# A change to a kernel

A Trainium2 kernel in raw Bass. Each change is traced through the code before it is run; then its result is given, and at the end why.

## The inputs

From the reference program:

~~~python
D_MODEL = 1024
BATCH = 1
SEQ = 256
DEPTH = 2
GROUP_HEADS = 4
HEAD_DIM = 64
GROUP_WIDTH = GROUP_HEADS * HEAD_DIM
N_GROUPS = 4
D_MIX = N_GROUPS * GROUP_WIDTH
BLOCK = 128
RET_CHUNK = 128
MLA_Q_RANK = 256
MLA_KV_RANK = 128
MLA_NOPE = 64
MLA_ROPE = 32
MLA_V = 64
ROPE_BASE = 10000.0
FORGET_BIAS_INIT = 4.0
PEER_HEADS = 8
PEER_KEYS = 128
PEER_EXPERTS = PEER_KEYS * PEER_KEYS
PEER_HALF = 128
PEER_QDIM = 2 * PEER_HALF
PEER_TOPK = 16
PEER_CHUNK = 128
EPS = 1e-6
IN_SPLITS = (GROUP_WIDTH,) * 4 + (GROUP_WIDTH,) * 3 + (GROUP_HEADS,) + (GROUP_WIDTH,) * 3 + (MLA_Q_RANK, MLA_KV_RANK, MLA_ROPE)
D_IN = sum(IN_SPLITS)
kernel_name = 'hybrid_ret_fox_sb_mla_peer'
_drawn_inputs = setup_inputs
def setup_inputs(seed: int = 0) -> dict:
    key = jax.random.key(seed)
    ks = jax.random.split(key, 16)
    f32 = jnp.float32
    def normal(k, shape, scale):
        return jax.random.normal(k, shape, f32) * scale
    def gain(k, shape):
        return 1.0 + 0.02 * jax.random.normal(k, shape, f32)
    return {
        'x': normal(ks[0], (BATCH, SEQ, D_MODEL), 1.0),
        'norm_mix': gain(ks[1], (DEPTH, D_MODEL)),
        'w_in': normal(ks[2], (DEPTH, D_MODEL, D_IN), D_MODEL ** -0.5),
        'b_forget': FORGET_BIAS_INIT + 0.5 * jax.random.normal(ks[3], (DEPTH, GROUP_HEADS), f32),
        'norm_cq': gain(ks[4], (DEPTH, MLA_Q_RANK)),
        'norm_ckv': gain(ks[5], (DEPTH, MLA_KV_RANK)),
        'w_uq': normal(ks[6], (DEPTH, MLA_Q_RANK, GROUP_HEADS * (MLA_NOPE + MLA_ROPE)), MLA_Q_RANK ** -0.5),
        'w_ukv': normal(ks[7], (DEPTH, MLA_KV_RANK, GROUP_HEADS * (MLA_NOPE + MLA_V)), MLA_KV_RANK ** -0.5),
        'head_gain': gain(ks[8], (DEPTH, D_MIX)),
        'w_out': normal(ks[9], (DEPTH, D_MIX, D_MODEL), D_MIX ** -0.5),
        'norm_ffn': gain(ks[10], (DEPTH, D_MODEL)),
        'w_query': normal(ks[11], (DEPTH, D_MODEL, PEER_HEADS * PEER_QDIM), D_MODEL ** -0.5),
        'sub_keys': normal(ks[12], (DEPTH, PEER_HEADS, 2, PEER_KEYS, PEER_HALF), PEER_HALF ** -0.5),
        'expert_u': normal(ks[13], (DEPTH, PEER_EXPERTS, D_MODEL), D_MODEL ** -0.5),
        'expert_v': normal(ks[14], (DEPTH, PEER_EXPERTS, D_MODEL), PEER_HEADS ** -0.5),
        'norm_final': gain(ks[15], (D_MODEL,)),
    }
def setup_inputs(seed=0):
    import zlib
    import numpy as np
    out = dict(_drawn_inputs(seed))
    spreads = {}
    factors = {'norm_cq': 3.09, 'norm_final': 2.886}
    for name, (base, spread) in spreads.items():
        noise = np.random.default_rng([zlib.crc32(name.encode()), seed]).standard_normal(out[name].shape)
        drawn = base * np.exp(spread * noise) if base else spread * noise
        out[name] = __import__('jax').numpy.asarray(drawn.astype(out[name].dtype))
    for name, factor in factors.items():
        out[name] = (out[name] * factor).astype(out[name].dtype)
    return out
~~~

## The kernel

This version passes the check below. Parts that the changes do not touch are left out, as marked.

~~~python
from contextlib import ExitStack
import numpy as np
import concourse.bass as bass
from concourse import mybir
F32 = mybir.dt.float32
F32R = mybir.dt.float32r
U32 = mybir.dt.uint32
ACT = mybir.ActivationFunctionType
ALU = mybir.AluOpType
AX_X = mybir.AxisListType.X
P = 128
D_MODEL = 1024
SEQ = 256
# ... lines 14 to 21 left out
PEER_HEADS = 8
PEER_KEYS = 128
TOPK = 16
EPS = 1e-6
ROPE_BASE = 10000.0
SCALE = HEAD_DIM ** -0.5
SCALE_MLA = MLA_QK ** -0.5
T = SEQ // P
# ... lines 30 to 35 stand in the diff
PAIRS = CHUNKS // 2
BLK = 3 * P
# ... lines 38 to 44 stand in the diff
    i = np.arange(P, dtype=np.float32)
    k, q = i[:, None], i[None, :]
    tri_ge = (k >= q).astype(np.float32)
# ... lines 48 to 76 left out
def hybrid_ret_fox_sb_mla_peer(nc, x, stream, gains, small, mixer_consts, fixed_consts, gain_final, out):
    with ExitStack() as ctx:
        def sb(name, shape, dt=F32):
            return ctx.enter_context(nc.sbuf_tensor(name, shape, dt))
        class Count:
            def __init__(self, name, per, first=0):
                self.sem, self.per, self.first = ctx.enter_context(nc.semaphore(name)), per, first
            def at(self, l, n):
                return l * self.per + (self.first + n)
        raw = sb("raw", [P, 4, CHUNK])
# ... lines 87 to 93 stand in the diff
        picked = sb("picked", [P, 3, T, PEER_HEADS * TOPK])
        ss = sb("ss", [P, 2, T])
# ... lines 96 to 106 stand in the diff
        rank_f = sb("rank_f", [P, 2, TOPK])
        match = sb("match", [P, 2, TOPK * TOPK])
# ... lines 109 to 120 stand in the diff
            assert used[0] <= E_TILES * SEQ, used[0]
            return arena[:, used[0] - n:used[0]]
        xn = carve(T * D_MODEL).rearrange("p (t d) -> p t d", t=T)
        wt = [carve(HEADS * BLK).rearrange("p (h n) -> p h n", h=HEADS) for _ in range(4)]
        consts = carve(MIXER_CONST_COLS)
        at, c = 0, {}
# ... lines 127 to 137 left out
        fs_t = carve(8 * SEQ).rearrange("p (j s) -> p j s", s=SEQ)
# ... lines 139 to 159 left out
        kd_t = ret_t
        ya = arena[:, c_at:c_at + 4 * T * GROUP_WIDTH].rearrange("p (g n) -> p g n", g=4)
        ysq = fs_t.rearrange("p j s -> p (j s)").rearrange("p (g n) -> p g n", g=4)
# ... lines 163 to 169 stand in the diff
        work = [ctx.enter_context(nc.psum_tensor(f"work{i}", [P, 512], F32)) for i in range(4)]
        raw_in = [Count(f"raw_in{i}", 16 * PAIRS // 2) for i in range(2)]
        head_in = Count("head_in", CHUNKS)
        rest_in = Count("rest_in", CHUNKS, 2)
# ... lines 174 to 180 stand in the diff
        x_ready = Count("x_ready", 1, 1)
        x_mid = Count("x_mid", 1)
        std_ready = Count("std_ready", 2)
# ... lines 184 to 226 left out
        hss_ready = Count("hss_ready", 1)
        hstd_ready = Count("hstd_ready", 1)
        score_out = Count("score_out", 8)
# ... lines 230 to 240 stand in the diff
        w_head_in = Count("w_head_in", E_TILES)
        w_rest_in = Count("w_rest_in", E_TILES, 2)
        out_done = Count("out_done", 0)
        act_step = Count("act_step", ACT_STEPS)
        dve_step = Count("dve_step", DVE_STEPS)
        route_step = Count("route_step", UNITS * ROUTE_STEPS)
# ... lines 247 to 254 left out
        def after_register_wait(eng):
            eng.sem_inc(passed, 1)
        block = ctx.enter_context(nc.Block())
        @block.sync
        def _(sp):
# ... lines 260 to 263 left out
            with sp.Fori(1, DEPTH * PAIRS // 2) as k:
                for slot in range(2):
                    sp.wait_ge(rest_in.sem, 4 * k + (2 * slot + rest_in.first - 2))
# ... lines 267 to 270 left out
        def _(pool):
            pool.dma_start(fixed[:], fixed_consts).then_inc(fixed_in.sem, 16)
            pool.dma_start(xs[:], x).then_inc(x_in.sem, 16)
            with pool.Fori(0, DEPTH) as l:
# ... lines 275 to 279 left out
            pool.dma_start(arena[:, 0:D_MODEL], gain_final.to_broadcast([P, D_MODEL])).then_inc(fixed_in.sem, 16)
        @block.tensor
        def _(pe):
            mm = nc.tensor.matmul
# ... lines 284 to 306 stand in the diff
                        mm(acc[2 * t + n][:], a_head(t), head[:, s, n * 512:(n + 1) * 512], start=first, stop=False)
                for t in range(T):
# ... lines 309 to 314 stand in the diff
                        ins = mm(acc[2 * t + n][:], a_head(t), rest[:, s, n * 512:(n + 1) * 512], start=False, stop=last)
                ins.then_inc(chunk_done.sem, 1)
            def wide(l, c0):
                for kt in range(KT):
                    wide_chunk(l, c0 + kt, kt % 2, lambda t: act_head[:, kt, t * P:(t + 1) * P],
                               lambda t: act_rest[:, kt, t * P:(t + 1) * P], kt == 0, kt == KT - 1)
            def turn(l, use):
                pe.wait_ge(xn_ready.sem, xn_ready.at(l, use + 1))
                for kt in range(KT):
                    for t in range(T):
                        ins = pe.transpose(work[kt // 2][:, (kt % 2) * SEQ + t * P:(kt % 2) * SEQ + (t + 1) * P],
                                           xn[:, t, kt * P:(kt + 1) * P], ident)
                    if kt % 2:
                        ins.then_inc(turned.sem, 1)
                pe.wait_ge(act_rest_in.sem, act_rest_in.at(l, 4 * use + 4))
            def keys_by_queries(o, k_t, q_t):
                mm(o[:, 0:SEQ], k_t[:, 0:P], q_t, start=True, stop=True)
                return mm(o[:, SEQ:BLK], k_t[:, P:SEQ], q_t[:, P:SEQ], start=True, stop=True)
            def weighted(g, w, v):
                for h in range(HEADS):
                    o = acc[g][:, h * HEAD_DIM:(h + 1) * HEAD_DIM]
                    mm(o, w[:, h, 0:P], v(0, h), start=True, stop=True)
                    o = acc[g][:, GROUP_WIDTH + h * HEAD_DIM:GROUP_WIDTH + (h + 1) * HEAD_DIM]
                    mm(o, w[:, h, P:SEQ], v(0, h), start=True, stop=False)
                    ins = mm(o, w[:, h, SEQ:BLK], v(1, h), start=False, stop=True)
                ins.then_inc(o_out.sem, 1)
            def rows(h):
                return slice((h % 2) * HEAD_DIM, (h % 2 + 1) * HEAD_DIM)
            with pe.Fori(0, DEPTH) as l:
                pe.wait_ge(x_ready.sem, x_ready.at(l, 0))
# ... lines 345 to 350 stand in the diff
                pe.wait_ge(bank_free.sem, bank_free.at(l, 4))
                for j in range(4):
                    for t in range(T):
                        ins = pe.transpose(work[j // 2][:, (j % 2) * SEQ + t * P:(j % 2) * SEQ + (t + 1) * P],
# ... lines 355 to 357 left out
                for h in range(HEADS):
                    keys_by_queries(work[h], ret_t[rows(h), 2 + h // 2, :], ret_t[rows(h), h // 2, :])\
# ... lines 360 to 375 left out
                mm(acc[0][:, HEADS:2 * HEADS], c["ones"], lf[:, 0, 0, :], start=False, stop=True).then_inc(fcum_out.sem, 1)
# ... lines 377 to 393 left out
                for h in range(HEADS):
                    mm(work[h][:, 0:BLK], c["tri_ge"], za[:, h, :], start=True, stop=False)
                    mm(work[h][:, P:SEQ], c["ones"], za[:, h, SEQ:BLK], start=False, stop=True).then_inc(cum_out.sem, 1)
# ... lines 397 to 413 left out
                def turn_weights(base):
                    for h in range(HEADS):
                        pe.wait_ge(soft_exp.sem, soft_exp.at(l, base + h + 1))
                        for j in range(3):
                            ins = pe.transpose(work[h][:, j * P:(j + 1) * P], soft[:, h, j * P:(j + 1) * P], ident)
# ... lines 419 to 424 left out
                for h in range(HEADS):
                    pe.wait_ge(soft_t_ready.sem, soft_t_ready.at(l, h + 1))
                    mm(work[h][:, 0:P], qd_t[0:MLA_QK, h, 0:P], kd_t[0:MLA_QK, h, 0:P], start=True, stop=True)
                    mm(work[h][:, P:BLK], qd_t[0:MLA_QK, h, P:SEQ], kd_t[0:MLA_QK, h, :], start=True, stop=True)\
# ... lines 429 to 432 left out
                weighted(3, wt[3], lambda t, h: mla_v[:, t, h, :])
                turn(l, 1)
# ... lines 435 to 442 stand in the diff
                        if t:
                            pe.wait_ge(score_in.sem, score_in.at(l, m4 + 1))
                        for m in range(4):
                            ins = mm(work[m4][:, m * P:(m + 1) * P], query_t[:, 4 * m4 + m, t * P:(t + 1) * P],
                                     keys_t[:, 4 * m4 + m, :], start=True, stop=True)
# ... lines 448 to 483 stand in the diff
                act.wait_ge(rest_in.sem, rest_in.at(l, cj - 1))
                nc.scalar.copy(head[:, slot, :], raw[:, raw_slot, :]).then_inc(head_in.sem, 1)
            def ahead(l, c0, n, j0=0):
                for j in range(j0, j0 + n):
                    split_head(l, c0 + (j + 2), j % 2, (j + 2) % 4)
# ... lines 489 to 493 left out
            def act_heads(l, use, g0):
                for b in range(4):
                    act.wait_ge(turned.sem, turned.at(l, 4 * use + b + 1))
                    for kt in (2 * b, 2 * b + 1):
                        ins = nc.scalar.activation(act_head[:, kt, :], work[b][:, (kt % 2) * SEQ:(kt % 2 + 1) * SEQ],
                                                   ACT.Copy, scale=gain[:, g0 + kt:g0 + kt + 1])
# ... lines 500 to 508 left out
            def weights_t(l, base, dst):
                for h in range(HEADS):
                    act.wait_ge(soft_turned.sem, soft_turned.at(l, base + h + 1))
                    nc.scalar.copy(dst[:, h, :], work[h][:, 0:BLK]).then_inc(soft_t_ready.sem, 1)
            eps = EPS
            with act.Fori(0, DEPTH) as l:
# ... lines 515 to 521 left out
                ahead(l, C_WIDE1, 8)
                act.wait_ge(chunk_done.sem, chunk_done.at(l, C_TALL))
                for t in range(T):
                    nc.scalar.copy(rv[:, t, :], acc[2 * t + 1][:, 0:GROUP_WIDTH])
                for t in range(T):
                    ins = nc.scalar.activation(rg[:, t, :], acc[2 * t + 1][:, GROUP_WIDTH:512], ACT.Silu)
                ins.then_inc(rv_ready.sem, 1)
# ... lines 529 to 535 stand in the diff
                for b in range(2):
                    ins = nc.scalar.copy(ret_t[:, 2 * b:2 * b + 2, :], work[b][:].rearrange("p (j s) -> p j s", s=SEQ))
                ins.then_inc(ret_t_ready.sem, 1)
                act.wait_ge(chunk_done.sem, chunk_done.at(l, C_OUT))
                for n in range(2):
                    ins = nc.scalar.copy(g2[:, 0, n * 512:(n + 1) * 512], acc[n][:])
# ... lines 542 to 544 left out
                for a, (c0, n) in enumerate(((CQ, MLA_Q_RANK), (CKV, MLA_KV_RANK))):
                    for t in range(T):
                        step(nc.scalar.activation(scratch[:, 0:n], g2[:, t, c0:c0 + n], ACT.Square,
# ... lines 548 to 551 left out
                for h in range(HEADS):
                    act.wait_ge(sc_out.sem, sc_out.at(l, h + 1))
                    nc.scalar.activation(zs[:, h, :], work[h][:, 0:BLK], ACT.Copy, scale=SCALE).then_inc(zs_ready.sem, 1)
# ... lines 555 to 577 left out
                for a, dst in enumerate((qd_t, kd_t)):
                    for b in range(2):
                        ins = nc.scalar.copy(dst[0:MLA_QK, 2 * b:2 * b + 2, :],
# ... lines 581 to 591 left out
                act_heads(l, 1, G_HEAD)
                ahead(l, C_OUT, 8)
# ... lines 594 to 604 stand in the diff
                        act.wait_ge(score_out.sem, score_out.at(l, 4 * t + m4 + 1))
# ... lines 606 to 635 stand in the diff
            act.wait_ge(x_ready.sem, DEPTH + 1)
            for t in range(T):
                nc.scalar.activation(arena[:, (2 + t) * D_MODEL:(3 + t) * D_MODEL], xs[:, t, :], ACT.Square,
                                     accum_out=ss[:, 0, t:t + 1]).then_inc(act_step.sem, 1)
            act.wait_ge(act_step.sem, DEPTH * ACT_STEPS + 2)
# ... lines 641 to 646 left out
        def _(dve):
            tt, ts = nc.vector.tensor_tensor, nc.vector.tensor_scalar
            dve.sem_inc(rest_in.sem, 2)
            dve.sem_inc(unit_done.sem, 1)
            dve.sem_inc(gate_used.sem, 2)
            dve.sem_inc(w_rest_in.sem, 2)
            dve.wait_ge(x_in.sem, 16)
            dve.sem_inc(x_ready.sem, 1)
            def split_rest(l, cj, slot, raw_slot):
                dve.wait_ge(head_in.sem, head_in.at(l, cj + 1))
                dve.wait_ge(chunk_done.sem, chunk_done.at(l, cj - 1))
                tt(rest[:, slot, :], raw[:, raw_slot, :], head[:, slot, :].bitcast(F32), ALU.subtract)\
# ... lines 659 to 665 stand in the diff
                for t in range(T):
                    ins = ts(xn[:, t, :], xs[:, t, :], ss[:, 1, t:t + 1], None, ALU.mult)
                ins.then_inc(xn_ready.sem, 1)
            def act_rests(l, use, g0):
                for b in range(4):
                    dve.wait_ge(act_head_in.sem, act_head_in.at(l, 4 * use + b + 1))
                    for kt in (2 * b, 2 * b + 1):
                        ins = nc.vector.scalar_tensor_tensor(
                            out=act_rest[:, kt, :], in0=work[b][:, (kt % 2) * SEQ:(kt % 2 + 1) * SEQ],
                            scalar=gain[:, g0 + kt:g0 + kt + 1], in1=act_head[:, kt, :].bitcast(F32),
                            op0=ALU.mult, op1=ALU.subtract)
                    ins.then_inc(act_rest_in.sem, 1)
            def rope(dst, src, table, heads, half, tmp, step):
                n = 2 * half
# ... lines 680 to 682 left out
                tt(a, src, cos[:, None, :].to_broadcast([P, heads, n]), ALU.mult)
                tt(b[:, :, 0:half], src[:, :, half:n], sin[:, None, 0:half].to_broadcast([P, heads, half]), ALU.mult)
                step(tt(b[:, :, half:n], src[:, :, 0:half], sin[:, None, half:n].to_broadcast([P, heads, half]), ALU.mult))
                ins = tt(dst, a, b, ALU.add)
# ... lines 687 to 690 left out
            def weights_max(l, base, n, scale, step):
                for h in range(HEADS):
# ... lines 693 to 695 left out
                    step(tt(soft[:, h, :], work[h][:, 0:BLK], c["causal"], ALU.add))
                    nc.vector.reduce_max(mx[:, 2 * n, 0, h:h + 1], soft[:, h, 0:P], AX_X)
                    step(nc.vector.reduce_max(mx[:, 2 * n, 1, h:h + 1], soft[:, h, P:BLK], AX_X))
                    ts(mx[:, 2 * n + 1, :, h], mx[:, 2 * n, :, h], -scale, None, ALU.mult).then_inc(soft_max.sem, 1)
# ... lines 700 to 707 stand in the diff
                dve.wait_ge(small_in.sem, small_in.at(l, 48))
                for t in range(T):
                    ahead(l, C_TALL, 2, 2 * t)
# ... lines 711 to 716 left out
                ahead(l, C_TALL, 4, 4)
                ahead(l, C_WIDE2, 8)
                dve.wait_ge(chunk_done.sem, chunk_done.at(l, C_OUT))
# ... lines 720 to 724 left out
                tt(lf[:, 0, :, :], g2[:, :, FF:FF + HEADS],
                   gain[:, None, G_BF:G_BF + HEADS].to_broadcast([P, T, HEADS]), ALU.add).then_inc(ff_ready.sem, 1)
# ... lines 727 to 733 left out
                for h in range(HEADS):
                    dve.wait_ge(sa_out.sem, sa_out.at(l, h + 1))
                    tt(wt[0][:, h, :], work[h][:, 0:BLK], decay[:, h, :], ALU.mult).then_inc(wa_ready.sem, 1)
# ... lines 737 to 743 left out
                nc.vector.scalar_tensor_tensor(out=lf[:, 0, :, :], in0=lf[:, 0, :, :], scalar=0.0, in1=lf[:, 1, :, :],
                                               op0=ALU.min, op1=ALU.subtract).then_inc(ls_ready.sem, 1)
# ... lines 746 to 749 left out
                ts(fc[:, :, 8 + HEADS:16], cum, -1.0 / SCALE, None, ALU.mult).then_inc(fc_ready.sem, 1)
# ... lines 751 to 759 left out
                tt(za[:, :, :], za[:, :, :], strict, ALU.mult).then_inc(sp_ready.sem, 1)
# ... lines 761 to 769 left out
                for h in range(HEADS):
                    dve.wait_ge(cum_out.sem, cum_out.at(l, h + 1))
                    tt(zs[:, h, :], zs[:, h, :], work[h][:, 0:BLK], ALU.subtract).then_inc(logw_ready.sem, 1)
                weights_max(l, 0, 0, SCALE, step)
                dve.wait_ge(ew_ready.sem, ew_ready.at(l, 1))
                tt(wt[2][:, :, :], za[:, :, :], strict, ALU.mult).then_inc(wc_ready.sem, 1)
# ... lines 776 to 797 left out
                for g in range(4):
                    ins = tt(xn[:, :, g * GROUP_WIDTH:(g + 1) * GROUP_WIDTH].rearrange("p t (h d) -> p t h d", d=HEAD_DIM),
                             ya[:, g, :].rearrange("p (t h d) -> p t h d", t=T, d=HEAD_DIM),
                             hss[:, 1, 8 * g:8 * g + 8].rearrange("p (t h) -> p t h", t=T)[:, :, :, None]
                             .to_broadcast([P, T, HEADS, HEAD_DIM]), ALU.mult)
                step(ins)
                tt(xn[:, :, 0:GROUP_WIDTH], xn[:, :, 0:GROUP_WIDTH], rg[:, :, :], ALU.mult).then_inc(xn_ready.sem, 1)
                act_rests(l, 1, G_HEAD)
                ahead(l, C_OUT, 8)
                def add_residual(done):
                    dve.wait_ge(chunk_done.sem, chunk_done.at(l, done))
                    for t in range(T):
                        for n in range(2):
                            x_part = xs[:, t, n * 512:(n + 1) * 512]
                            ins = tt(x_part, x_part, acc[2 * t + n][:], ALU.add)
                    return ins
                add_residual(C_QUERY).then_inc(x_mid.sem, 1)
# ... lines 815 to 919 stand in the diff
            nc.vector.reciprocal(ss[:, 1, :], ss[:, 1, :]).then_inc(dve_step.sem, 1)
            dve.wait_ge(dve_step.sem, DEPTH * DVE_STEPS + 1)
            dve.wait_ge(fixed_in.sem, 32)
            for t in range(T):
                ins = nc.vector.scalar_tensor_tensor(out=xs[:, t, :], in0=xs[:, t, :], scalar=ss[:, 1, t:t + 1],
                                                     in1=arena[:, 0:D_MODEL], op0=ALU.mult, op1=ALU.mult)
            ins.then_inc(rot_ready.sem, 1)
def stream_layout(w_in, w_out, w_query, expert_u, expert_v):
# ... lines 928 to 933 left out
    def tall(m):
        return m.reshape(KT, P, -1, P).transpose(2, 1, 0, 3).reshape(-1, P, CHUNK)
    second = np.concatenate([fv, sv, cq, ckv, kr, ff], 1)
    second = np.pad(second, ((0, 0), (0, D_MODEL - second.shape[1])))
# ... lines 938 to 975 left out
~~~

## The check

Each version is built for the chip and then run in the instruction-level simulator with its race detector on. The run must end, and the outputs must be finite and agree with the reference within bounds. A version can fail by a data race, a semaphore race, a deadlock, NaN or inf, wrong values, a read of memory that it has not written, or a refusal by the build. The simulator fills memory that was never written with NaN and refuses most reads of bytes that still belong to an earlier tile. The race detector takes semaphore waits and drains, with what follows from them, as order. Queue order serves between TensorE's matmuls and transposes, except in the row-tile case below; on another engine it does not order a compute instruction's write after an earlier compute instruction's read, whatever the distance. It also counts as data races, when nothing orders them, two engines on one PSUM bank and 32-partition quadrant, reads included; two matmuls from different row tiles of one tiling mode into one bank and quadrant; and two Pool instructions in which different Q7 cores both read or both write the same 16 partitions, the cores being counted from each operand's start partition. A wait on an engine's compute instruction covers its earlier compute instructions. Most reads of SBUF or PSUM bytes last written under another tensor's name are refused, padding included.

## Change 1, to the kernel above

~~~diff
--- before.py
+++ after.py
@@ -30,6 +30,7 @@
 KT = D_MODEL // P
 CHUNK = KT * P
 E_TILES = PEER_KEYS
+HALF = E_TILES // 2
 C_WIDE1, C_TALL, C_WIDE2, C_OUT, C_QUERY, C_U = 0, 8, 16, 24, 32, 48
 C_V = C_U + E_TILES
 CHUNKS = C_V + E_TILES
@@ -38,7 +39,7 @@
 FV, SV, CQ, CKV, KR, FF = 0, 256, 512, 768, 896, 928
 NEG_BIG = -1e30
 NEG_OUT = -3.0e38
-ACT_STEPS, DVE_STEPS, ROUTE_STEPS = 12, 43, 19
+ACT_STEPS, DVE_STEPS, ROUTE_STEPS = 12, 41, 16
 G_MIX, G_HEAD, G_FFN, G_CQ, G_CKV, G_BF, GAINS = 0, 8, 16, 24, 26, 27, 31
 W_UQ, W_UKV, W_KEYS, SMALL = 0, 768, 1280, 1280 + 16 * PEER_KEYS
 def constants():
@@ -87,7 +88,7 @@
         head = sb("head", [P, 2, CHUNK], F32R)
         rest = sb("rest", [P, 2, CHUNK], F32R)
         xs = sb("xs", [P, T, D_MODEL])
-        arena = sb("arena", [P, (E_TILES + 1) * SEQ])
+        arena = sb("arena", [P, E_TILES * SEQ])
         gain = sb("gain", [P, GAINS])
         fixed = sb("fixed", [P, 2 * P])
         ident, iota = fixed[:, 0:P], fixed[:, P:2 * P]
@@ -96,11 +97,15 @@
         css = sb("css", [P, 2, 2, T])
         hss = sb("hss", [P, 2, 32])
         gs = sb("gs", [P, 2, T, PEER_HEADS])
+        picked_t = sb("picked_t", [P, 3, SEQ])
+        hot1 = sb("hot1", [P, 2, 4, HALF])
+        hot2 = sb("hot2", [P, 2, 4, P])
         top_v = sb("top_v", [P, 2, TOPK])
         top_i = sb("top_i", [P, 2, TOPK], U32)
         top_f = sb("top_f", [P, 2, TOPK])
-        left = sb("left", [P, TOPK * TOPK])
+        left = sb("left", [P, 2, P])
         cand = sb("cand", [P, TOPK * TOPK])
+        stage = sb("stage", [P, 2, P])
         best_v = sb("best_v", [P, TOPK])
         best_i = sb("best_i", [P, TOPK], U32)
         rank_i = sb("rank_i", [P, 2, TOPK], U32)
@@ -109,12 +114,8 @@
         with nc.sbuf_tensor("act_head", [P, KT, SEQ], F32R) as act_head, \
                 nc.sbuf_tensor("act_rest", [P, KT, SEQ], F32R) as act_rest:
             pass
-        picked_t = sb("picked_t", [P, 3, SEQ])
-        hot1 = sb("hot1", [P, 8, P])
-        hot2 = sb("hot2", [P, 8, P])
         w_head = sb("w_head", [P, 2, SEQ], F32R)
         w_rest = sb("w_rest", [P, 2, SEQ], F32R)
-        sb("rest_of_act", [P, 256])
         used = [0]
         def carve(n):
             used[0] += n
@@ -163,7 +164,7 @@
         query_t = arena[:, T * D_MODEL:T * D_MODEL + 16 * SEQ].rearrange("p (m s) -> p m s", s=SEQ)
         assert 16 * SEQ <= 4 * HEADS * BLK
         acts = arena[:, 0:E_TILES * SEQ].rearrange("p (i s) -> p i s", s=SEQ)
-        SCORE_SLOT = E_TILES + 1 - T * PEER_HEADS
+        SCORE_SLOT = E_TILES - T * PEER_HEADS
         def scores(unit):
             return arena[:, bass.ds((unit + SCORE_SLOT) * SEQ, SEQ)]
         acc = [ctx.enter_context(nc.psum_tensor(f"acc{i}", [P, 512], F32)) for i in range(4)]
@@ -174,7 +175,7 @@
         head_free = Count("head_free", CHUNKS, 2)
         chunk_done = Count("chunk_done", CHUNKS, 2)
         TALLS = 4 + 8 + E_TILES // 2
-        bank_free = Count("bank_free", TALLS, 4)
+        bank_free = Count("bank_free", TALLS, 2)
         fixed_in = Count("fixed_in", 0)
         x_in = Count("x_in", 0)
         small_in = Count("small_in", 48)
@@ -230,11 +231,12 @@
         score_in = Count("score_in", 8)
         UNITS = T * PEER_HEADS
         unit_done = Count("unit_done", UNITS, 1)
-        gate_ready = Count("gate_ready", 1)
         gate_exp = Count("gate_exp", 1)
         gates_done = Count("gates_done", 1)
         picked_turned = Count("picked_turned", 1)
-        GROUPS = SEQ // 4
+        picked_t_in = Count("picked_t_in", 1)
+        staged = Count("staged", UNITS)
+        GROUPS = 2 * SEQ // 4
         hot_ready = Count("hot_ready", GROUPS)
         gate_out = Count("gate_out", GROUPS)
         gate_used = Count("gate_used", GROUPS, 2)
@@ -284,23 +286,33 @@
             pe.sem_inc(head_free.sem, 2)
             pe.sem_inc(chunk_done.sem, 2)
             pe.wait_ge(fixed_in.sem, 16)
-            def tall_block(l, c0, use0):
-                for j in range(8):
+            def tall_block(l, c0, pair0, between=None):
+                for j in range(4):
                     s, bank = j % 2, work[j // 2]
                     o = bank[:, (j % 2) * SEQ:(j % 2 + 1) * SEQ]
                     if j % 2 == 0:
-                        pe.wait_ge(bank_free.sem, bank_free.at(l, use0 + (j // 2 - 3)))
+                        pe.wait_ge(bank_free.sem, bank_free.at(l, pair0 + (j // 2 - 1)))
                     pe.wait_ge(head_in.sem, head_in.at(l, c0 + (j + 1)))
                     for kt in range(KT):
                         w = head[:, s, kt * P:(kt + 1) * P]
                         mm(o, w, act_head[:, kt, :], start=(kt == 0), stop=False)
                         ins = mm(o, w, act_rest[:, kt, :], start=False, stop=False)
                     ins.then_inc(head_free.sem, 1)
+                    if between:
+                        between(j)
                     pe.wait_ge(rest_in.sem, rest_in.at(l, c0 + (j + 1)))
                     for kt in range(KT):
-                        ins = mm(o, rest[:, s, kt * P:(kt + 1) * P], act_head[:, kt, :], start=False, stop=(kt == KT - 1))
+                        ins = mm(o, rest[:, s, kt * P:(kt + 1) * P], act_head[:, kt, :],
+                                 start=False, stop=(kt == KT - 1))
                     ins.then_inc(chunk_done.sem, 1)
-            def wide_chunk(l, cj, s, a_head, a_rest, first, last):
+            def gates_of(l, n, b):
+                pe.wait_ge(hot_ready.sem, hot_ready.at(l, n + 1))
+                pe.wait_ge(gate_used.sem, gate_used.at(l, n - 1))
+                for q in range(4):
+                    ins = mm(work[2 + b][:, q * HALF:(q + 1) * HALF], hot2[:, b, q, :], hot1[:, b, q, :],
+                             start=True, stop=True)
+                ins.then_inc(gate_out.sem, 1)
+            def wide_chunk(l, cj, s, a_head, a_rest, first, last, between=None):
                 pe.wait_ge(head_in.sem, head_in.at(l, cj + 1))
                 for t in range(T):
                     for n in range(2):
@@ -309,6 +321,8 @@
                     for n in range(2):
                         ins = mm(acc[2 * t + n][:], a_rest(t), head[:, s, n * 512:(n + 1) * 512], start=False, stop=False)
                 ins.then_inc(head_free.sem, 1)
+                if between:
+                    between()
                 pe.wait_ge(rest_in.sem, rest_in.at(l, cj + 1))
                 for t in range(T):
                     for n in range(2):
@@ -345,6 +359,7 @@
                 turn(l, 0)
                 wide(l, C_WIDE1)
                 tall_block(l, C_TALL, 0)
+                tall_block(l, C_TALL + 4, 2)
                 pe.wait_ge(rot_ready.sem, rot_ready.at(l, 1))
                 pe.wait_ge(rv_ready.sem, rv_ready.at(l, 1))
                 wide(l, C_WIDE2)
@@ -435,8 +450,8 @@
                 wide(l, C_OUT)
                 turn(l, 2)
                 after_register_wait(pe)
-                with pe.Fori(0, 2) as half:
-                    tall_block(l, C_QUERY + half * 8, 4 + half * 4)
+                with pe.Fori(0, 4) as k:
+                    tall_block(l, C_QUERY + k * 4, 4 + k * 2)
                 pe.wait_ge(bank_free.sem, bank_free.at(l, 4 + 8))
                 for t in range(T):
                     for m4 in range(4):
@@ -448,36 +463,35 @@
                         ins.then_inc(score_out.sem, 1)
                 pe.wait_ge(score_in.sem, score_in.at(l, 8))
                 after_register_wait(pe)
-                with pe.Fori(0, E_TILES // 8) as u:
-                    tall_block(l, C_U + u * 8, 12 + u * 4)
-                pe.wait_ge(bank_free.sem, bank_free.at(l, TALLS))
+                with pe.Fori(0, UNITS) as u:
+                    tall_block(l, C_U + u * 4, 12 + u * 2)
                 pe.wait_ge(gates_done.sem, gates_done.at(l, 1))
                 for a in range(3):
                     for t in range(T):
-                        ins = pe.transpose(work[a // 2][:, (a % 2) * SEQ + t * P:(a % 2) * SEQ + (t + 1) * P],
+                        ins = pe.transpose(work[2 + a // 2][:, (a % 2) * SEQ + t * P:(a % 2) * SEQ + (t + 1) * P],
                                            picked[:, a, t, :], ident)
                 ins.then_inc(picked_turned.sem, 1)
-                with pe.Fori(0, GROUPS // 2) as g:
-                    for b in range(2):
-                        pe.wait_ge(hot_ready.sem, hot_ready.at(l, 2 * g + (b + 1)))
-                        pe.wait_ge(gate_used.sem, gate_used.at(l, 2 * g + (b - 1)))
-                        for q in range(4):
-                            ins = mm(work[2 + b][:, q * P:(q + 1) * P], hot2[:, 4 * b + q, :], hot1[:, 4 * b + q, :],
-                                     start=True, stop=True)
-                        ins.then_inc(gate_out.sem, 1)
-                def v_block(i0, first, last):
+                pe.wait_ge(picked_t_in.sem, picked_t_in.at(l, 1))
+                after_register_wait(pe)
+                with pe.Fori(0, HALF // 4) as u:
+                    tall_block(l, C_U + HALF + u * 4, 12 + HALF // 2 + u * 2,
+                               lambda j: gates_of(l, 4 * u + j, j % 2))
+                def v_block(i0, first, last, with_gates):
                     for j in range(4):
                         pe.wait_ge(w_head_in.sem, w_head_in.at(l, i0 + (j + 1)))
                         pe.wait_ge(w_rest_in.sem, w_rest_in.at(l, i0 + (j + 1)))
                         wide_chunk(l, C_V + i0 + j, j % 2, lambda t: w_head[:, j % 2, t * P:(t + 1) * P],
-                                   lambda t: w_rest[:, j % 2, t * P:(t + 1) * P], first and j == 0, last and j == 3)
-                v_block(0, True, False)
-                with pe.Fori(1, E_TILES // 4 - 1) as v:
-                    v_block(4 * v, False, False)
-                v_block(E_TILES - 4, False, True)
+                                   lambda t: w_rest[:, j % 2, t * P:(t + 1) * P], first and j == 0, last and j == 3,
+                                   (lambda: gates_of(l, GROUPS // 2 + i0 + j, j % 2)) if with_gates else None)
+                v_block(0, True, False, True)
+                with pe.Fori(1, HALF // 4) as v:
+                    v_block(4 * v, False, False, True)
+                with pe.Fori(HALF // 4, E_TILES // 4 - 1) as v:
+                    v_block(4 * v, False, False, False)
+                v_block(E_TILES - 4, False, True, False)
         @block.scalar
         def _(act):
-            act.sem_inc(bank_free.sem, 4)
+            act.sem_inc(bank_free.sem, 2)
             def split_head(l, cj, slot, raw_slot):
                 act.wait_ge(raw_in[raw_slot // 2].sem, raw_in[raw_slot // 2].at(l, 4 * (cj + (4 - raw_slot))))
                 act.wait_ge(head_free.sem, head_free.at(l, cj - 1))
@@ -529,7 +543,7 @@
                 for b in range(4):
                     ahead(l, C_TALL, 2, 2 * b)
                     act.wait_ge(chunk_done.sem, chunk_done.at(l, C_TALL + 2 * b + 2))
-                    nc.scalar.copy(fs_t[:, 2 * b:2 * b + 2, :], work[b][:].rearrange("p (j s) -> p j s", s=SEQ))\
+                    nc.scalar.copy(fs_t[:, 2 * b:2 * b + 2, :], work[b % 2][:].rearrange("p (j s) -> p j s", s=SEQ))\
                         .then_inc(bank_free.sem, 1)
                 ahead(l, C_WIDE2, 8)
                 act.wait_ge(ret_turned.sem, ret_turned.at(l, 1))
@@ -594,11 +608,11 @@
                 act.wait_ge(x_mid.sem, x_mid.at(l, 1))
                 std(l, 1, step)
                 act_heads(l, 2, G_FFN)
-                with act.Fori(0, 2) as half:
-                    for b in range(4):
-                        ahead(l, C_QUERY + half * 8, 2, 2 * b)
-                        act.wait_ge(chunk_done.sem, chunk_done.at(l, C_QUERY + half * 8 + (2 * b + 2)))
-                        nc.scalar.copy(query_t[:, bass.ds(half * 8 + 2 * b, 2), :],
+                with act.Fori(0, 4) as k:
+                    for b in range(2):
+                        ahead(l, C_QUERY + k * 4, 2, 2 * b)
+                        act.wait_ge(chunk_done.sem, chunk_done.at(l, C_QUERY + k * 4 + (2 * b + 2)))
+                        nc.scalar.copy(query_t[:, bass.ds(k * 4 + 2 * b, 2), :],
                                        work[b][:].rearrange("p (j s) -> p j s", s=SEQ)).then_inc(bank_free.sem, 1)
                 for t in range(T):
                     for m4 in range(4):
@@ -606,30 +620,41 @@
                         at = (SCORE_SLOT + t * PEER_HEADS + 2 * m4) * SEQ
                         nc.scalar.copy(arena[:, at:at + 512], work[m4][:]).then_inc(score_in.sem, 1)
                 nc.scalar.preload_act_table(ACT.Gelu)
-                with act.Fori(0, E_TILES // 8) as u:
-                    act.wait_ge(unit_done.sem, unit_done.at(l, u))
-                    for b in range(4):
-                        ahead(l, C_U + u * 8, 2, 2 * b)
-                        act.wait_ge(chunk_done.sem, chunk_done.at(l, C_U + u * 8 + (2 * b + 2)))
-                        nc.scalar.activation(acts[:, bass.ds(u * 8 + 2 * b, 2), :],
+                def activations(i0):
+                    for b in range(2):
+                        ahead(l, C_U + i0, 2, 2 * b)
+                        act.wait_ge(chunk_done.sem, chunk_done.at(l, C_U + i0 + (2 * b + 2)))
+                        nc.scalar.activation(acts[:, bass.ds(i0 + 2 * b, 2), :],
                                              work[b][:].rearrange("p (j s) -> p j s", s=SEQ), ACT.Gelu)\
                             .then_inc(bank_free.sem, 1)
-                act.wait_ge(gate_ready.sem, gate_ready.at(l, 1))
+                with act.Fori(0, UNITS) as u:
+                    act.wait_ge(unit_done.sem, unit_done.at(l, u))
+                    nc.scalar.copy(stage[:, :, :], scores(u).rearrange("p (a n) -> p a n", a=2)).then_inc(staged.sem, 1)
+                    activations(u * 4)
+                act.wait_ge(unit_done.sem, unit_done.at(l, UNITS))
                 nc.scalar.activation(picked[:, 2, :, :], picked[:, 2, :, :], ACT.Exp).then_inc(gate_exp.sem, 1)
+                nc.scalar.preload_act_table(ACT.Gelu)
+                with act.Fori(0, HALF // 4) as u:
+                    activations(HALF + u * 4)
                 def weight_head(i, slot):
                     act.wait_ge(chunk_done.sem, chunk_done.at(l, C_V + i - 1))
                     act.wait_ge(w_rest_in.sem, w_rest_in.at(l, i - 1))
                     nc.scalar.copy(w_head[:, slot, :], acts[:, i, :]).then_inc(w_head_in.sem, 1)
                 def v_block(i0, last):
                     for j in range(4):
+                        if isinstance(i0, int) and i0 + j + 1 == HALF:
+                            act.wait_ge(gate_used.sem, gate_used.at(l, GROUPS))
                         if not (last and j == 3):
                             weight_head(i0 + (j + 1), (j + 1) % 2)
                         if not (last and j >= 2):
                             split_head(l, C_V + i0 + (j + 2), j % 2, (j + 2) % 4)
-                act.wait_ge(gate_used.sem, gate_used.at(l, GROUPS))
+                act.wait_ge(gate_used.sem, gate_used.at(l, GROUPS // 2))
                 weight_head(0, 0)
                 v_block(0, False)
-                with act.Fori(1, E_TILES // 4 - 1) as v:
+                with act.Fori(1, HALF // 4 - 1) as v:
+                    v_block(4 * v, False)
+                v_block(HALF - 4, False)
+                with act.Fori(HALF // 4, E_TILES // 4 - 1) as v:
                     v_block(4 * v, False)
                 v_block(E_TILES - 4, True)
                 assert step.n == ACT_STEPS, step.n
@@ -659,7 +684,7 @@
                     .then_inc(rest_in.sem, 1)
             def ahead(l, c0, n, j0=0):
                 for j in range(j0, j0 + n):
-                    split_rest(l, c0 + (j + 2), j % 2, (j + 2) % 4)
+                    split_rest(l, c0 + (j + 1), (j + 1) % 2, (j + 1) % 4)
             def norm_tokens(l, use, step):
                 dve.wait_ge(std_ready.sem, std_ready.at(l, use + 1))
                 step(nc.vector.reciprocal(ss[:, 1, :], ss[:, 1, :]))
@@ -700,8 +725,7 @@
             with dve.Fori(0, DEPTH) as l:
                 step = Steps(dve, dve_step, l)
                 norm_tokens(l, 0, step)
-                for j in range(2):
-                    split_rest(l, j, j, j)
+                split_rest(l, 0, 0, 0)
                 act_rests(l, 0, G_MIX)
                 ahead(l, C_WIDE1, 8)
                 dve.wait_ge(chunk_done.sem, chunk_done.at(l, C_TALL))
@@ -815,105 +839,126 @@
                 dve.wait_ge(x_mid.sem, x_mid.at(l, 1))
                 norm_tokens(l, 1, step)
                 act_rests(l, 2, G_FFN)
-                with dve.Fori(0, 2) as half:
-                    ahead(l, C_QUERY + half * 8, 8)
+                with dve.Fori(0, 4) as k:
+                    ahead(l, C_QUERY + k * 4, 4)
                 dve.wait_ge(score_in.sem, score_in.at(l, 8))
                 after_register_wait(dve)
                 with dve.Fori(0, UNITS) as u:
-                    n_step = [0]
-                    def rstep(ins):
+                    marks = [0]
+                    def mark(ins):
                         ins.then_inc(route_step.sem, 1)
-                        n_step[0] += 1
-                        dve.wait_ge(route_step.sem, l * route_step.per + u * ROUTE_STEPS + n_step[0])
+                        marks[0] += 1
+                        return marks[0]
+                    def seen(n):
+                        dve.wait_ge(route_step.sem, l * route_step.per + u * ROUTE_STEPS + n)
                         after_register_wait(dve)
-                    def pass_chunk(j):
-                        split_rest(l, C_U + u * 8 + (j + 2), j % 2, (j + 2) % 4)
-                    s = scores(u)
-                    def top16(part, values, index):
-                        rstep(nc.vector.max(part[:, 0:8], values))
-                        nc.vector.max_index(index[:, 0:8], part[:, 0:8], values)
-                        work_v = left[:, 0:values.shape[1]]
-                        rstep(nc.vector.match_replace(work_v, part[:, 0:8], values, NEG_OUT))
-                        rstep(nc.vector.max(part[:, 8:16], work_v))
-                        rstep(nc.vector.max_index(index[:, 8:16], part[:, 8:16], work_v))
-                    pass_chunk(0)
-                    rstep(nc.vector.tensor_copy(cand[:, :], s))
-                    top16(top_v[:, 0, :], cand[:, 0:P], top_i[:, 0, :])
-                    pass_chunk(1)
-                    top16(top_v[:, 1, :], cand[:, P:2 * P], top_i[:, 1, :])
-                    pass_chunk(2)
-                    nc.vector.tensor_copy(top_f[:, :, :], top_i[:, :, :])
-                    rstep(tt(cand[:, :].rearrange("p (a b) -> p a b", a=TOPK),
-                             top_v[:, 0, :, None].to_broadcast([P, TOPK, TOPK]),
-                             top_v[:, 1, None, :].to_broadcast([P, TOPK, TOPK]), ALU.add))
-                    pass_chunk(3)
-                    best = best_v
-                    top16(best, cand[:, :], best_i)
-                    pass_chunk(4)
+                    vec = nc.vector
+                    first_s, second_s = stage[:, 0, :], stage[:, 1, :]
+                    ahead(l, C_U + u * 4, 1)
+                    dve.wait_ge(staged.sem, staged.at(l, u + 1))
+                    after_register_wait(dve)
+                    a = mark(vec.max(top_v[:, 0, 0:8], first_s))
+                    b = mark(vec.max(top_v[:, 1, 0:8], second_s))
+                    seen(a)
+                    vec.max_index(top_i[:, 0, 0:8], top_v[:, 0, 0:8], first_s)
+                    a = mark(vec.match_replace(left[:, 0, :], top_v[:, 0, 0:8], first_s, NEG_OUT))
+                    seen(b)
+                    vec.max_index(top_i[:, 1, 0:8], top_v[:, 1, 0:8], second_s)
+                    b = mark(vec.match_replace(left[:, 1, :], top_v[:, 1, 0:8], second_s, NEG_OUT))
+                    seen(a)
+                    a = mark(vec.max(top_v[:, 0, 8:16], left[:, 0, :]))
+                    seen(b)
+                    b = mark(vec.max(top_v[:, 1, 8:16], left[:, 1, :]))
+                    ahead(l, C_U + u * 4, 1, 1)
+                    seen(b)
+                    vec.max_index(top_i[:, 0, 8:16], top_v[:, 0, 8:16], left[:, 0, :])
+                    a = mark(vec.max_index(top_i[:, 1, 8:16], top_v[:, 1, 8:16], left[:, 1, :]))
+                    b = mark(tt(cand[:, :].rearrange("p (a b) -> p a b", a=TOPK),
+                                top_v[:, 0, :, None].to_broadcast([P, TOPK, TOPK]),
+                                top_v[:, 1, None, :].to_broadcast([P, TOPK, TOPK]), ALU.add))
+                    seen(a)
+                    vec.tensor_copy(top_f[:, :, :], top_i[:, :, :])
+                    seen(b)
+                    a = mark(vec.max(best_v[:, 0:8], cand[:, :]))
+                    seen(a)
+                    vec.max_index(best_i[:, 0:8], best_v[:, 0:8], cand[:, :])
+                    left_c = left[:, :, :].rearrange("p a n -> p (a n)")
+                    a = mark(vec.match_replace(left_c, best_v[:, 0:8], cand[:, :], NEG_OUT))
+                    ahead(l, C_U + u * 4, 1, 2)
+                    seen(a)
+                    seen(mark(vec.max(best_v[:, 8:16], left_c)))
+                    seen(mark(vec.max_index(best_i[:, 8:16], best_v[:, 8:16], left_c)))
                     ts(rank_i[:, 0, :], best_i[:, :], 4, None, ALU.logical_shift_right)
-                    rstep(ts(rank_i[:, 1, :], best_i[:, :], 15, None, ALU.bitwise_and))
-                    rstep(nc.vector.tensor_copy(rank_f[:, :, :], rank_i[:, :, :]))
-                    for a in range(2):
-                        ins = tt(match[:, a, :].rearrange("p (k r) -> p k r", k=TOPK),
-                                 rank_f[:, a, :, None].to_broadcast([P, TOPK, TOPK]),
-                                 iota[:, None, 0:TOPK].to_broadcast([P, TOPK, TOPK]), ALU.is_equal)
-                    rstep(ins)
-                    pass_chunk(5)
-                    for a in range(2):
-                        m = match[:, a, :].rearrange("p (k r) -> p k r", k=TOPK)
-                        ins = tt(m, m, top_f[:, a, None, :].to_broadcast([P, TOPK, TOPK]), ALU.mult)
-                    rstep(ins)
-                    pass_chunk(6)
-                    for a in range(2):
-                        ins = nc.vector.reduce_sum(rank_f[:, a, :], match[:, a, :].rearrange("p (k r) -> p k r", k=TOPK), AX_X)
-                    rstep(ins)
-                    pass_chunk(7)
-                    flat = picked[:, :, :, :].rearrange("p a t n -> p a (t n)")
-                    nc.vector.tensor_copy(flat[:, 0:2, bass.ds(u * TOPK, TOPK)], rank_f[:, :, :])
-                    nc.vector.tensor_copy(flat[:, 2, bass.ds(u * TOPK, TOPK)], best[:, :]).then_inc(unit_done.sem, 1)
-                    assert n_step[0] == ROUTE_STEPS, n_step[0]
-                dve.wait_ge(unit_done.sem, unit_done.at(l, UNITS))
+                    a = mark(ts(rank_i[:, 1, :], best_i[:, :], 15, None, ALU.bitwise_and))
+                    flat = picked[:, :, :, :].rearrange("p a t n -> p a (t n)")[:, :, bass.ds(u * TOPK, TOPK)]
+                    ts(flat[:, 2, :], best_v[:, :], best_v[:, 0:1], None, ALU.subtract)
+                    seen(a)
+                    seen(mark(vec.tensor_copy(rank_f[:, :, :], rank_i[:, :, :])))
+                    m = match[:, :, :].rearrange("p a (k r) -> p (a k) r", k=TOPK)
+                    seen(mark(tt(m, rank_f[:, :, :].rearrange("p a k -> p (a k)")[:, :, None]
+                                 .to_broadcast([P, 2 * TOPK, TOPK]),
+                                 iota[:, None, 0:TOPK].to_broadcast([P, 2 * TOPK, TOPK]), ALU.is_equal)))
+                    m = match[:, :, :].rearrange("p a (k r) -> p a k r", k=TOPK)
+                    a = mark(tt(m, m, top_f[:, :, None, :].to_broadcast([P, 2, TOPK, TOPK]), ALU.mult))
+                    ahead(l, C_U + u * 4, 1, 3)
+                    seen(a)
+                    vec.reduce_sum(flat[:, 0:2, :], m, AX_X).then_inc(unit_done.sem, 1)
+                    assert marks[0] == ROUTE_STEPS, marks[0]
                 gate = picked[:, 2, :, :].rearrange("p t (h k) -> p (t h) k", k=TOPK)
                 gsum = gs[:, :, :, :].rearrange("p a t h -> p a (t h)")
-                step(nc.vector.tensor_copy(gsum[:, 0, :], gate[:, :, 0]))
-                tt(gate, gate, gsum[:, 0, :, None].to_broadcast([P, UNITS, TOPK]), ALU.subtract).then_inc(gate_ready.sem, 1)
                 dve.wait_ge(gate_exp.sem, gate_exp.at(l, 1))
                 step(nc.vector.reduce_sum(gsum[:, 0, :], gate, AX_X))
                 step(nc.vector.reciprocal(gsum[:, 1, :], gsum[:, 0, :]))
                 tt(gate, gate, gsum[:, 1, :, None].to_broadcast([P, UNITS, TOPK]), ALU.mult).then_inc(gates_done.sem, 1)
                 dve.wait_ge(picked_turned.sem, picked_turned.at(l, 1))
-                nc.vector.tensor_copy(picked_t[:, 0:2, :], work[0][:].rearrange("p (a s) -> p a s", a=2))
-                step(nc.vector.tensor_copy(picked_t[:, 2, :], work[1][:, 0:SEQ]))
+                nc.vector.tensor_copy(picked_t[:, 0:2, :], work[2][:].rearrange("p (a s) -> p a s", a=2))
+                nc.vector.tensor_copy(picked_t[:, 2, :], work[3][:, 0:SEQ]).then_inc(picked_t_in.sem, 1)
+                dve.wait_ge(picked_t_in.sem, picked_t_in.at(l, 1))
                 after_register_wait(dve)
-                with dve.Fori(0, GROUPS // 2) as g:
-                    for b in range(2):
-                        for q in range(4):
-                            tok = g * 8 + (4 * b + q)
-                            ts(hot2[:, 4 * b + q, :], iota, picked_t[:, 1, bass.ds(tok, 1)],
-                               picked_t[:, 2, bass.ds(tok, 1)], ALU.is_equal, ALU.mult)
-                            ins = ts(hot1[:, 4 * b + q, :], iota, picked_t[:, 0, bass.ds(tok, 1)], None, ALU.is_equal)
-                        ins.then_inc(hot_ready.sem, 1)
-                    for b in range(2):
-                        dve.wait_ge(gate_out.sem, gate_out.at(l, 2 * g + (b + 1)))
-                        a = acts[:, :, bass.ds(g * 8 + 4 * b, 4)]
-                        tt(a, a, work[2 + b][:].rearrange("p (q i) -> p i q", q=4), ALU.mult).then_inc(gate_used.sem, 1)
+                def make_hot(half, g, b):
+                    now = bass.ds(4 * g, 4) if not isinstance(g, int) else slice(4 * g, 4 * g + 4)
+                    tt(hot1[:, b, :, :], iota[:, None, half * HALF:(half + 1) * HALF].to_broadcast([P, 4, HALF]),
+                       picked_t[:, 0, now, None].to_broadcast([P, 4, HALF]), ALU.is_equal)
+                    for q in range(4):
+                        tok = bass.ds(4 * g + q, 1) if not isinstance(g, int) else slice(4 * g + q, 4 * g + q + 1)
+                        ins = ts(hot2[:, b, q, :], iota, picked_t[:, 1, tok], picked_t[:, 2, tok],
+                                 ALU.is_equal, ALU.mult)
+                    ins.then_inc(hot_ready.sem, 1)
+                def apply_gates(half, g, b):
+                    dve.wait_ge(gate_out.sem, gate_out.at(l, half * (GROUPS // 2) + g + 1))
+                    now = bass.ds(4 * g, 4) if not isinstance(g, int) else slice(4 * g, 4 * g + 4)
+                    a = acts[:, half * HALF:(half + 1) * HALF, now]
+                    tt(a, a, work[2 + b][:, 0:4 * HALF].rearrange("p (q i) -> p i q", q=4), ALU.mult)\
+                        .then_inc(gate_used.sem, 1)
+                with dve.Fori(0, HALF // 4) as u:
+                    for j in range(4):
+                        make_hot(0, 4 * u + j, j % 2)
+                        ahead(l, C_U + HALF + u * 4, 1, j)
+                        apply_gates(0, 4 * u + j, j % 2)
                 def weight_rest(i, slot):
                     dve.wait_ge(w_head_in.sem, w_head_in.at(l, i + 1))
                     dve.wait_ge(chunk_done.sem, chunk_done.at(l, C_V + i - 1))
                     tt(w_rest[:, slot, :], acts[:, i, :], w_head[:, slot, :].bitcast(F32), ALU.subtract)\
                         .then_inc(w_rest_in.sem, 1)
-                def v_block(i0, last):
+                def v_block(i0, last, with_gates):
                     for j in range(4):
+                        if with_gates:
+                            make_hot(1, i0 + j, j % 2)
                         if not (last and j == 3):
-                            weight_rest(i0 + (j + 1), (j + 1) % 2)
-                        if not (last and j >= 2):
-                            split_rest(l, C_V + i0 + (j + 2), j % 2, (j + 2) % 4)
-                dve.wait_ge(gate_used.sem, gate_used.at(l, GROUPS))
+                            ahead(l, C_V + i0, 1, j)
+                            if not (with_gates and j == 3):
+                                weight_rest(i0 + (j + 1), (j + 1) % 2)
+                        if with_gates:
+                            apply_gates(1, i0 + j, j % 2)
+                            if j == 3:
+                                weight_rest(i0 + (j + 1), (j + 1) % 2)
                 weight_rest(0, 0)
-                v_block(0, False)
-                with dve.Fori(1, E_TILES // 4 - 1) as v:
-                    v_block(4 * v, False)
-                v_block(E_TILES - 4, True)
+                v_block(0, False, True)
+                with dve.Fori(1, HALF // 4) as v:
+                    v_block(4 * v, False, True)
+                with dve.Fori(HALF // 4, E_TILES // 4 - 1) as v:
+                    v_block(4 * v, False, False)
+                v_block(E_TILES - 4, True, False)
                 add_residual(CHUNKS).then_inc(x_ready.sem, 1)
                 assert step.n == DVE_STEPS, step.n
             dve.wait_ge(std_ready.sem, DEPTH * 2 + 1)
~~~

### Trace

1. Hunks in order.
- Constants: HALF = 64, DVE_STEPS 41, ROUTE_STEPS 16.
- `arena` loses one 256-column slot. `picked_t`, `hot1`, `hot2` leave the bytes shared with `act_head`/`act_rest`; `stage` is new; `left` becomes [P,2,P]; `rest_of_act` goes.
- `SCORE_SLOT` = 112. `bank_free` first = 2. `gate_ready` goes; `picked_t_in` and `staged` come. GROUPS = 128.
- PE: `tall_block` takes four chunks on work[0] and work[1]; `gates_of` uses work[2], work[3] and runs inside the second U half and the first V half.
- ACT: `fs_t` from `work[b % 2]`, query in four trips, `stage` copies, split Gelu loops, split V loops.
- DVE: rest splits run one chunk ahead, routing is rewritten, gates are applied in halves.

2. Space in bytes per partition. raw 16384, head, rest and xs 24576, arena 131072: 172032. gain 124, fixed 1024, picked 3072, ss/css/hss/gs 432: 176684. picked_t 3072, hot1 2048, hot2 4096: 185900. top_* 384, left, cand, stage 3072, best_* 128, rank_* 256, match 2048: 191788. act_head and act_rest 16384: 208172. The usable size is about 208 KiB = 212992. It fits with about 4,600 to spare, and padding on a few small tensors does not use that.

3. Rest order. DVE does chunk 0, then `ahead` gives 1..8, 9..16, 17..24, 25..32, 33..48, 49..112, 113..176, and V gives 177..303. CHUNKS is 304, so each chunk is split once. Slots (j+1)%2 and (j+1)%4 match cj%2 and cj%4, since every c0 is a multiple of 4. Can ACT starve? `split_head(cj)` waits for rests through cj-2. At C_TALL, head 11 needs rest 9, which DVE's first `ahead(l, C_TALL, 2, 0)` makes from head 9, already split. SP needs rests only through the pair's first chunk minus 3. No cycle.

4. Bank counts. Pair p waits `at(l, p-1)`, so p-1 frees are in and pair p-2, the last user of the same bank, is free. Frees per layer: 4+8+64 = 76 = TALLS. Pair bases: 0 and 2, 4+2k, 12+2u, 44+2u. The wait on `bank_free` at TALLS is gone, but the transposes moved to work[2] and work[3], whose score copies are covered by `score_in.at(l, 8)`. ACT's pending reads touch work[0] and work[1] only.

5. Does ACT read scores that it wrote itself with nothing between? `stage` for u=0 reads slot 112, written at t=0, m4=0. ACT later waits `score_out` 5, which PE gives only after `score_in` 1. That orders units 0..7. Units 8..15 follow `unit_done`, which DVE raises only after `score_in.at(l, 8)`. Ordered.

6. `stage` reuse: trip u waits value 16l+1+u, so u units are finished, and the final reduce's increment covers earlier DVE reads. Acts 0..63 never reach slots 112..127. Acts 64 up are written after `unit_done.at(l, UNITS)`, hence after all `staged` copies.

7. Routing marks: max, max, replace, replace, max, max (6), max_index, cand (8), max, replace, max, max_index (12), rank_i, rank_f, equal, mult (16). This equals ROUTE_STEPS. Is `left` overwritten early by `left_c`? Its readers end with the max_index marked `a`, and `seen(a)` precedes the `top_f` copy. `top_i` was last written by that same instruction. `seen(b)` before `max` covers `cand`. `match` from the prior unit is read by the unmarked-for-route reduce; the next unit's `seen` calls come later on the queue and cover it. `best_v` is read by the subtract, followed by more `seen` calls before its next write. The subtract uses column 0, the maximum, as the old gate code did. Dropped `step` calls: 43-2 = 41.

8. Unit trip u=0 for a cycle. DVE rest 49 uses head 49, waits `staged` 1. ACT copies, splits 50 and 51. DVE rests 50, 51; rest 52 needs head 52, which ACT splits after chunks 48 and 49 are done; their rests exist. `unit_done` then releases u=1. u=15 ends with rest 112.

9. Gates, first half. ACT exp, DVE normalises, PE transposes, DVE copies, `picked_t_in` is waited by both DVE and PE. At u=0, j=0: `hot_ready` 1, rest 113 from head 113; PE does chunk 112's head part, then `gates_of` n=0 with `gate_used` initial 2, needed 1. DVE gets `gate_out` 1. At j=2, buffer b=0 is rewritten after `gate_out` 1, and PE's work[2] write waits `gate_used` 3, meaning group 0 applied. At j=3, rest 116 needs head 116, after chunks 112 and 113 and their Gelu; free. Last trip: group 63, rest 176. 64 groups of 4 tokens cover 256. Acts 0..63 are finished before `gate_exp`; concurrent Gelu writes go to 64..127.

10. Shapes: hot1 [P,4,64], hot2 [P,128] stationary, output 64 columns each at q*64, the DVE read takes 256 columns as "p i q" [P,64,4]. Each matmul is a single start/stop group, so clearing bits in the bank harms nothing. Scalars are fp32.

11. Aliasing: `w_head` shares bytes with `act_head`. `weight_head(0)` waits only chunks through C_V-2 and `gate_used` 64, and gate 63 is issued before chunk 175's rest matmuls read `act_head`. Can it overwrite them? ACT's last `activations` waited `chunk_done.at(l, C_V)`, all of 0..175. Closed; `w_rest` follows `w_head_in`.

12. V half. Trip 0, j=0: PE needs weights 0, present; DVE makes hot 64, rest 177, weight_rest 1, then waits gate 64, issued inside chunk 176. j=3: weight 3 was made at j=2, so chunk 179 can start; `weight_rest(4)` follows. At i0=60, j=3: ACT waits `gate_used` 128 before weight_head 64; DVE's rest C_V+64 uses a head split at ACT's j=2, PE's chunk 239 needs only weight 63, DVE applies group 127, then waits w_head 64. No cycle. DVE writes acts 64.. after `w_head_in` 1, later than all Gelu writes. ACT's loop over v=1..14 reads at most index 60. The last block makes weights 125..127 and heads and rests through 303.

13. The arena place of `keys_t` and the pool's reload waits are in omitted lines, so whether slot 112 meets `keys_t` cannot be read.

14. No fault stands. The riskiest access is `weight_head(0)` over `act_head` bytes, closed by `act.wait_ge(chunk_done.sem, ...)` in the last `activations`. Next comes `stage` reading ACT's own scores, closed by the `score_out` wait at t=1 for units 0..7 and by `unit_done` for units 8..15. The forecast is that the version should pass, with doubt left for the unseen arena layout.

Verdict before the run: it passes the check (chance of passing: 82 in 100).

### Result

The version passed the check.

## Why change 1 passed

A near version read memory that it had not written, or went out of bounds:

~~~text
RuntimeError: Attempt to read data for sbuf tensor act_head (id: 29) accessed memory that's potentially conflicting with
  - picked_t (line 81, 
~~~

From that version to this one:

~~~diff
--- before.py
+++ after.py
@@ -98,4 +98,7 @@
         hss = sb("hss", [P, 2, 32])
         gs = sb("gs", [P, 2, T, PEER_HEADS])
+        picked_t = sb("picked_t", [P, 3, SEQ])
+        hot1 = sb("hot1", [P, 2, 4, HALF])
+        hot2 = sb("hot2", [P, 2, 4, P])
         top_v = sb("top_v", [P, 2, TOPK])
         top_i = sb("top_i", [P, 2, TOPK], U32)
@@ -112,7 +115,4 @@
                 nc.sbuf_tensor("act_rest", [P, KT, SEQ], F32R) as act_rest:
             pass
-        picked_t = sb("picked_t", [P, 3, SEQ])
-        hot1 = sb("hot1", [P, 2, 4, HALF])
-        hot2 = sb("hot2", [P, 2, 4, P])
         w_head = sb("w_head", [P, 2, SEQ], F32R)
         w_rest = sb("w_rest", [P, 2, SEQ], F32R)
~~~

The easiest place to break is the operand `act_head`. The second half of U, `pe.Fori(0, HALF // 4)`, still runs `mm(o, w, act_head[:, kt, :], ...)` after DVE has written `picked_t`, and while it writes `hot1` and `hot2`. `act_head` and `act_rest` are closed with `pass`, so tensors declared after that block reuse their bytes.

In the near version `picked_t`, `hot1` and `hot2` stood after it: 3072 + 2048 + 4096 = 9216 bytes, over all 8192 of `act_head` and the first 1024 of `act_rest`. Its message names a read of `act_head` conflicting with `picked_t`. The likely reader is a matmul of that second half; the cut message does not name it. Here the three are declared before `top_v` and have bytes of their own.

The kernel before the change could share, because PE ran all U chunks before the transposes that feed `picked_t`.

`w_head` and `w_rest` still share. They are safe because the last `activations` waits `chunk_done` through chunk 175 before `weight_head(0)`, and `weight_rest` waits `w_head_in`. The rule on bytes under another tensor's name comes from the check and the message.

The trace in hindsight. The forecast was right. Step 2 gives the three tensors separate space, and its sum recounts to 208172 bytes, under the limit of about 208 KiB. Step 11 closes the remaining overlap, `w_head` on `act_head`. Step 1 notes that `picked_t`, `hot1` and `hot2` leave the shared bytes, but no step says why they must: step 9 follows the interleaving without naming the `act_head` reads beside the `picked_t` and hot writes. The near version's fault was therefore only half seen. Step 13 rested on left-out lines about `keys_t`; the pass settles that doubt for the simulator only. The space doubt is settled for this build. Nothing was run on a chip.

To carry over. When a change interleaves a later phase with loops that still read an operand, list every tensor allocated over that operand's bytes. Each one written during the overlap needs bytes of its own, or a wait covering the operand's last read.
